# A change to a kernel

A Trainium2 kernel in raw Bass. Each change is traced through the code before it is run; then its result is given, and at the end why.

## The inputs

From the reference program:

~~~python
D_MODEL = 2048
BATCH = 1
SEQ = 256
DEPTH = 2
N_MEM = 256
EPS = 1e-6
N_EVEN = (DEPTH + 1) // 2
N_ODD = DEPTH // 2
SB_HEADS = 4
SB_HEAD_DIM = 256
SB_WIDTH = SB_HEADS * SB_HEAD_DIM
SB_BLOCK = 128
SB_MASK_VALUE = -1e4
POOL_WINDOWS = (2, 4, 8, 16)
POOL_GROUPS = len(POOL_WINDOWS)
POOL_WIDTH = D_MODEL - SB_WIDTH
POOL_GROUP_DIM = POOL_WIDTH // POOL_GROUPS
EVEN_IN = 3 * SB_WIDTH + POOL_WIDTH
GLA_HEADS = 4
GLA_KEY_DIM = D_MODEL // 2
GLA_VAL_DIM = D_MODEL
GLA_HK = GLA_KEY_DIM // GLA_HEADS
GLA_HV = GLA_VAL_DIM // GLA_HEADS
GLA_GATE_RANK = 16
GLA_GATE_NORMALIZER = 16.0
GLA_CHUNK = 64
ODD_IN = 2 * GLA_KEY_DIM + 2 * GLA_VAL_DIM + GLA_GATE_RANK
X_HEADS = 4
X_HEAD_DIM = D_MODEL // X_HEADS
D_FF = -(-8 * D_MODEL // (3 * 256)) * 256
kernel_name = "stickbreak_pool_gla_hybrid_trunk"
F32 = jnp.float32
_drawn_inputs = setup_inputs
def setup_inputs(seed: int = 0) -> dict:
    key = jax.random.key(seed)
    ks = jax.random.split(key, 20)
    def nrm(k, shape, fan_in):
        return jax.random.normal(k, shape, F32) * (fan_in ** -0.5)
    D = D_MODEL
    return {
        "x": jax.random.normal(ks[0], (BATCH, SEQ, D), F32),
        "mem": jax.random.normal(ks[1], (BATCH, N_MEM, D), F32),
        "norms": 1.0 + 0.1 * jax.random.normal(ks[2], (DEPTH, 6, D), F32),
        "mem_norm": 1.0 + 0.1 * jax.random.normal(ks[3], (D,), F32),
        "even_w_in": nrm(ks[4], (N_EVEN, D, EVEN_IN), D),
        "pool_w": nrm(ks[5], (N_EVEN, POOL_GROUPS, POOL_GROUP_DIM, POOL_GROUP_DIM), POOL_GROUP_DIM),
        "pool_scale": 1.0 + 0.1 * jax.random.normal(ks[6], (N_EVEN, POOL_WIDTH), F32),
        "even_w_out": nrm(ks[7], (N_EVEN, D, D), D),
        "odd_w_in": nrm(ks[8], (N_ODD, D, ODD_IN), D),
        "gla_gate_w": nrm(ks[9], (N_ODD, GLA_GATE_RANK, GLA_KEY_DIM), GLA_GATE_RANK),
        "gla_gate_b": 0.1 * jax.random.normal(ks[10], (N_ODD, GLA_KEY_DIM), F32),
        "gla_gnorm": 1.0 + 0.1 * jax.random.normal(ks[11], (N_ODD, GLA_HV), F32),
        "odd_w_out": nrm(ks[12], (N_ODD, GLA_VAL_DIM, D), GLA_VAL_DIM),
        "xattn_wq": nrm(ks[13], (DEPTH, D, D), D),
        "xattn_wk": nrm(ks[14], (DEPTH, D, D), D),
        "xattn_wv": nrm(ks[15], (DEPTH, D, D), D),
        "xattn_wo": nrm(ks[16], (DEPTH, D, D), D),
        "ffn_w_gate": nrm(ks[17], (DEPTH, D, D_FF), D),
        "ffn_w_up": nrm(ks[18], (DEPTH, D, D_FF), D),
        "ffn_w_down": nrm(ks[19], (DEPTH, D_FF, D), D_FF),
    }
def setup_inputs(seed=0):
    import zlib
    import numpy as np
    out = dict(_drawn_inputs(seed))
    spreads = {}
    factors = {}
    for name, (base, spread) in spreads.items():
        noise = np.random.default_rng([zlib.crc32(name.encode()), seed]).standard_normal(out[name].shape)
        drawn = base * np.exp(spread * noise) if base else spread * noise
        out[name] = __import__('jax').numpy.asarray(drawn.astype(out[name].dtype))
    for name, factor in factors.items():
        out[name] = (out[name] * factor).astype(out[name].dtype)
    return out
~~~

## The kernel

This version passes the check below. Parts that the changes do not touch are left out, as marked.

~~~python
from collections import namedtuple
from contextlib import ExitStack
import concourse.bass as bass
from concourse import mybir
F32 = mybir.dt.float32
F32R = mybir.dt.float32r
ALU = mybir.AluOpType
ACT = mybir.ActivationFunctionType
AX_X = mybir.AxisListType.X
P = 128
NB = 512
EPS = 1e-6
MASKED = -1e4
CHUNK = 2048
W_SLOTS = 4
HALF = CHUNK // 2
WIDE = 5
# ... lines 18 to 21 left out
def build(nc, x, mem, norms, mem_norm, even_w_in, pool_w, pool_scale, even_w_out, odd_w_in, gate_w,
          gate_b, gnorm, odd_w_out, wq, wk, wv, wo, w_gate, w_up, w_down, out):
    T, D = x.shape
    MT = T // P
    KT = D // P
    FF = w_gate.shape[2]
    FT = FF // P
    LAYERS = norms.shape[0]
    SBH, SBD = 4, 256
    SBW = SBH * SBD
    GH, GK, GV, CH = 4, 256, 512, 64
# ... lines 33 to 42 left out
        for summed in seven:
# ... lines 44 to 69 left out
    for l in range(LAYERS):
# ... lines 71 to 90 left out
        stage(f"pre_x{l}", rounds=2)
# ... lines 92 to 95 left out
        stage(f"x_out{l}", (False, True))
        stage(f"pre_ff{l}", rounds=2)
        stage(f"gu{l}", (False,) + (True,) * (STRIPS - 1), rounds=STRIPS, taken=False)
        stage(f"down{l}", rows=FT)
    TURNS = ["pre_x0", "pre_ff0", "pre_mix1", "pre_x1", "pre_ff1"]
    NORMS = [f"{n}{l}" for l in range(LAYERS) for n in ("pre_mix", "pre_x", "pre_ff")]
    POSTS = [f"{n}{l}" for l in range(LAYERS) for n in ("mix_out", "x_out", "down")]
# ... lines 103 to 109 stand in the diff
        return 16 * (RELOADS.index(name) + 1)
    def turn_counts(name, i):
        pl, k = (plan["gla_qk_end"], 0) if name == "gla_qk" and i else (plan[name], i)
        return pl["r"] + k, pl["rf"] + k
    def roots_until(pre):
        return 2 if pre == "mem_norm" else 4 + 4 * (TURNS.index(pre) + 1)
    def strip_of(name, i=0):
        return plan[name]["strips"][i]
    def sums_used(name, i):
        return strip_of(name, i).c + 6 + W_SLOTS
    def cut(w, s):
        return w.rearrange("(s k p) n -> s p k n", s=4, p=P)[s]
    with ExitStack() as ctx:
# ... lines 123 to 132 left out
        def sem(name):
            return ctx.enter_context(nc.semaphore(name))
        KB = 1024
# ... lines 136 to 140 left out
        xres = sb("xres", [MT, D])
# ... lines 142 to 147 left out
        pre_gain = place("pre_gain", [D], F32, stage_at)
        gain = place("gain", [D], F32, area + 48 * KB)
# ... lines 150 to 164 left out
        xg = place("xg", [MT, D], F32, area + 16 * KB)
        hx = place("hx", [MT, D], F32, area + 32 * KB)
# ... lines 167 to 205 left out
        rstd = sb("rstd", [MT])
# ... lines 207 to 211 left out
        half = sb("half", [8])
# ... lines 213 to 222 left out
        ps = ctx.enter_context(nc.psum_tensor("ps", [P, 8, NB], F32))
        kv_dram = nc.dram_tensor("kv_scratch", (LAYERS, 2, P, KT * T), F32, kind="Internal").ap()
        x_dram = nc.dram_tensor("x_scratch", (P, MT * D), F32, kind="Internal").ap()
# ... lines 226 to 228 left out
        snaps_added = sem("snaps_added")
        prod_done = sem("prod_done")
        mid_taken = sem("mid_taken")
        sums_done = sem("sums_done")
# ... lines 233 to 239 stand in the diff
        m0_done = sem("m0_done")
        bank_free = [sem(f"bank_free{i}") for i in range(8)]
        work_full = [None] * WORK + [sem(f"work_full{i}") for i in range(WORK, 8)]
        x_in = sem("x_in")
        x_again = sem("x_again")
# ... lines 245 to 260 left out
        down_done = sem("down_done")
        xs_ready = sem("xs_ready")
        x_final = sem("x_final")
        y_scaled = sem("y_scaled")
# ... lines 265 to 270 stand in the diff
        jit_done = sem("jit_done")
        z_done = sem("z_done")
        z_masked = sem("z_masked")
        l_done = sem("l_done")
# ... lines 275 to 301 left out
        def stepper(eng, s):
            n = [0]
            def then(ins):
                n[0] += 1
                ins.then_inc(s, 1)
                eng.wait_ge(s, n[0])
# ... lines 308 to 314 left out
        def last_quad(st):
            if st.g is None:
                return [[(2, 3, (m0_done, st.a + 2))], [(3, 3, (w_used, st.c + 8 + W_SLOTS))]]
            return [[(0, 2, (m0_done, st.a + 1)), (2, 3, (m0_done, st.a + 2))],
                    [(1, 2, (w_used, st.c + 9 + W_SLOTS)), (3, 3, (w_used, st.c + SUMMED + W_SLOTS))]]
        def last_rows(l):
            down, n0 = plan[f"down{l}"], 5 * l
            first = [(WORK + n, n, (down_done, n0 + n + 1)) for n in range(4)]
            if l < LAYERS - 1:
                done = (w_used, down["c"] + FT + W_SLOTS)
# ... lines 325 to 330 left out
        def _(sp):
            def load(n, src):
# ... lines 333 to 340 left out
                if n >= WIDE:
                    summed, count = slot_free[n - WIDE]
                    sp.wait_ge(add_done if summed else lo_done, count)
# ... lines 344 to 346 left out
                sp.dma_start(dst, src).then_inc(wide_full[n % WIDE], 16)
# ... lines 348 to 358 left out
            def memory(b):
                cols = slice(b * NB, (b + 1) * NB)
                sp.dma_start(memx[:, 0, cols], mem[0:P, cols]).then_inc(mem_in[b], 16)
# ... lines 362 to 372 left out
                    strips("gla_qk", odd_w_in)
                    strips("gla_v", odd_w_in, 2 * GH * GK)
                    strips("gla_r", odd_w_in, 2 * GH * GK + GH * GV)
                    strips("mix_out1", odd_w_out)
# ... lines 377 to 382 left out
            for i, (m, cols) in enumerate(out_parts):
                sp.wait_ge(x_final, i + 1)
                sp.dma_start(out[m * P:(m + 1) * P, cols], xres[:, m, cols]).then_inc(y_out, 16)
            sp.wait_ge(y_out, 16 * len(out_parts))
        @block.gpsimd
        def _(pool):
            then = stepper(pool, pool_step)
            def load_gain(row):
                pool.dma_start(gain[:], row.partition_broadcast(P)).then_inc(gain_in, 16)
            def load_pre_gain(row):
                pool.dma_start(pre_gain[:], row.partition_broadcast(P)).then_inc(pre_gain_in, 16)
# ... lines 394 to 396 left out
            nc.gpsimd.memset(half[:], -0.5).then_inc(consts_done, 1)
# ... lines 398 to 404 left out
            def roots(ms, dst=rstd):
                for m in ms:
                    n_roots[0] += 1
                    pool.wait_ge(var_done, n_roots[0])
                    nc.gpsimd.tensor_tensor(dst[:, m:m + 1], var[:, m:m + 1], half[:, 0:1], ALU.pow)\
# ... lines 410 to 413 left out
            def spill_x(xs):
                for m in range(MT):
                    pool.wait_ge(x_done, xs - 1 + m)
                    pool.dma_start(x_dram[:, m * D:(m + 1) * D], xres[:, m, :]).then_inc(x_kept, 16)
# ... lines 418 to 424 stand in the diff
            pool.wait_ge(h_done, 2)
            pool.wait_ge(work_full[7], plan[f"mk{LAYERS - 1}"]["rf"] + 2)
            for s_kv in kv_out:
# ... lines 428 to 453 left out
            for l in range(LAYERS):
                if l == 0:
                    load_pre_gain(norms[0, 2])
                    pool.wait_ge(w_used, sums_used("sb_vu", 1))
                    pool.dma_start(xres[:], x.rearrange("(m p) n -> p m n", p=P)).then_inc(x_again, 16)
                    pool.wait_ge(bank_free[7], plan["pool_map"]["r"] + 2)
                    load_gain(norms[0, 1])
                else:
# ... lines 462 to 468 left out
                            .then_inc(sc_done, 1)
                    pool.wait_ge(osq_done, 1)
                    nc.gpsimd.tensor_tensor(orstd[:], ovar[:], half[:], ALU.pow).then_inc(oroot_done, 1)
# ... lines 472 to 485 stand in the diff
                pool.dma_start(vx[:].rearrange("p m n -> p (m n)"), kv_dram[l, 1]).then_inc(kv_in, 16)
                pool.wait_ge(pv_done, 8 * (l + 1))
                load_pre_gain(norms[l, 4])
                load_gain(norms[l, 3])
                reload_x(f"x_out{l}", sums_used(f"x_out{l}", 1))
# ... lines 491 to 493 left out
                reload_x(f"gu{l}", sums_used(f"gu{l}", STRIPS - 1))
                if l < LAYERS - 1:
                    pool.wait_ge(work_full[7], plan[f"gu{l}"]["rf"] + STRIPS)
# ... lines 497 to 509 left out
        def _(act):
            then = stepper(act, act_step)
# ... lines 512 to 516 left out
            def hi(c, src):
                act.wait_ge(w_used, c + 1)
                nc.scalar.activation(w_hi[:, c % W_SLOTS, :], src, ACT.Copy).then_inc(hi_done, 2)
            def split(st, s):
                hi(st.c + s, landed(st.n + s))
            def split_halves(st, s):
                c = st.c + s
                act.wait_ge(w_used, c + 1)
                src = landed(st.n + s)
                for h in range(2):
                    part = slice(h * HALF, (h + 1) * HALF)
                    nc.scalar.activation(w_hi[:, c % W_SLOTS, part], src[:, part], ACT.Copy).then_inc(hi_done, 1)
            nothing = lambda: None
# ... lines 530 to 547 left out
            def rest8(st, before_6=nothing, before_7=nothing):
                split(st, 4)
                split(st, 5)
                before_6()
                split(st, 6)
                before_7()
                split(st, 7)
# ... lines 555 to 596 left out
            def token_hi(name):
                s_sum, s_hi, _ = sums_of(name)
                act.wait_ge(sums_done, SUM_STAGES.index(name) + 1)
# ... lines 600 to 633 left out
            def transposed(name, dst, nxt, before_5=nothing, second=nothing, scale=None, pre=None, at_lead=nothing,
                           before_8=nothing, before_9=nothing, at_end=nothing, behind_left=nothing):
                pl = plan[name]
                def first_use():
                    if scale is not None:
                        act.wait_ge(rstd_done, roots_until(pre))
# ... lines 640 to 682 left out
            def square_parts(m, last, junk=y):
                for b, n, done in last:
                    act.wait_ge(*done)
# ... lines 686 to 688 left out
            def turn(st, last, nxt, summed=False):
                early = len(last[1]) > 1
                square_parts(0, last[0])
                if summed:
                    split_halves(st, 0)
                    square_parts(1, last[1][:1])
                else:
                    square_parts(1, last[1][:early])
                    split_halves(st, 0)
                split_halves(st, 1)
                round_transposes(nxt, 0)
                split_halves(st, 2)
                square_parts(1, last[1][early:])
                split_halves(st, 3)
                round_transposes(nxt, 1)
                def new_x():
                    for m in range(MT):
                        xs_squared[0] += 1
                        act.wait_ge(x_done, xs_squared[0])
                        square_x(m)
                return new_x
            def output(name, st_next, nxt):
                st, st1 = plan[name]["strips"]
                rest8(st)
                left_squares = lambda: (square_banks([(0, 0)], 0), square_banks([(1, 0)], 1))
                def take_right():
                    for m in range(MT):
                        if m == 0:
                            act.wait_ge(m0_done, st.a + 2)
                        else:
                            act.wait_ge(w_used, st.c + 8 + W_SLOTS)
                        cols, bank = slice(NB, 2 * NB), ps[:, 2 + m, :]
                        nc.scalar.activation(y[:, m, cols], bank, ACT.Copy)
                        nc.scalar.activation(hx[:, m, cols], bank, ACT.Square, accum_out=ssq_part[:, m, 1:2])                            .then_inc(bank_free[2 + m], 1)
                if st1.g is None:
                    lead(st1, left_squares, lambda: (square_banks([(2, 1)], 0), square_banks([(3, 1)], 1)))
                    rest8(st1, before_7=lambda: (square_banks([(0, 2)], 0), square_banks([(1, 2)], 1)))
                else:
                    lead(st1, left_squares, take_right, lambda: token_hi(name))
                    rest11(st1, y[:, 0, 3 * NB:], y[:, 1, 3 * NB:])
                return turn(st_next, last_quad(st1), nxt, st1.g is not None)
# ... lines 730 to 751 left out
            first = strip_of("mk0")
# ... lines 753 to 789 left out
            for l in range(LAYERS):
# ... lines 791 to 822 left out
                else:
# ... lines 824 to 902 left out
                    nxt = strip_of("mix_out1")
# ... lines 904 to 914 left out
                late = output(f"mix_out{l}", strip_of(f"xq{l}"), f"pre_x{l}")
# ... lines 916 to 939 left out
                late = output(f"x_out{l}", strip_of(f"gu{l}"), f"pre_ff{l}")
                pl = plan[f"gu{l}"]
                gu = pl["strips"]
# ... lines 943 to 970 left out
                jit0 = l * FT
# ... lines 972 to 985 left out
                more = l < LAYERS - 1
                last = last_rows(l)
                if more:
                    late = turn(strip_of("gla_qk"), last, f"pre_mix{l + 1}")
# ... lines 990 to 993 left out
        def _(dve):
            then = stepper(dve, dve_step)
            def src_of(n):
                return wide[n % WIDE][:]
            def split(st, s, halves=None):
                c, at_slot = st.c + s, (st.c + s) % W_SLOTS
                src = src_of(st.n + s)
# ... lines 1001 to 1013 left out
            def add(out, a, b):
                nc.vector.tensor_tensor(out, a, b, ALU.add).then_inc(add_done, 1)
            def loaded(n):
                dve.wait_ge(wide_full[n % WIDE], 16 * (n // WIDE + 1))
            nothing = lambda: None
# ... lines 1019 to 1045 left out
            def rest8(st, before_5=nothing, before_7=nothing, before_6=nothing):
                split(st, 4)
                before_5()
                split(st, 5)
                before_6()
                split(st, 6)
                before_7()
                split(st, 7)
# ... lines 1054 to 1067 left out
            def snaps_to_banks(st, q_sb, p5_sb):
                dve.wait_ge(snap, 5 * st.g + 5)
                nc.vector.tensor_tensor(ps[:, 3, :], ps[:, 3, :], p5_sb, ALU.add).then_inc(snaps_added, 1)
                dve.wait_ge(w_used, st.c + 6 + W_SLOTS)
                nc.vector.tensor_tensor(ps[:, 2, :], ps[:, 2, :], q_sb, ALU.add).then_inc(snaps_added, 1)
# ... lines 1073 to 1084 left out
            def token_adds(name):
                s_sum = sums_of(name)[0]
                def first():
                    if name == "sb_qk":
                        dve.wait_ge(w_used, sums_used("mv1", 1))
# ... lines 1090 to 1096 left out
                def second():
# ... lines 1098 to 1103 left out
            def token_lo(name):
                s_sum, s_hi, s_lo = sums_of(name)
                dve.wait_ge(sums_hi, SUM_STAGES.index(name) + 1)
# ... lines 1107 to 1116 left out
            def gain_ready(kind=0):
                gains[kind] += 1
                dve.wait_ge((gain_in, pre_gain_in)[kind], 16 * gains[kind])
            def normed(m, src, g):
                nc.vector.scalar_tensor_tensor(out=y[:, m, :], in0=src[:, m, :], scalar=rstd[:, m:m + 1],
                                               in1=g[:], op0=ALU.mult, op1=ALU.mult).then_inc(h_done, 1)
# ... lines 1123 to 1135 left out
            def take_m1(st, q, dst, scale=None):
                def run():
                    dve.wait_ge(w_used, st.c + 4 * q + 4 + W_SLOTS)
                    src = ps[:, 2 * q + 1, :]
# ... lines 1140 to 1143 left out
            def transposed(name, dst, nxt, before_6=nothing, second=nothing, scale=None, at_lead=nothing,
                           before_7=nothing, before_9=nothing):
                pl, before_5 = plan[name], before_6
                for i, st in enumerate(pl["strips"]):
# ... lines 1148 to 1156 left out
                    if st.g is None:
                        first_sums, other_sums = token_adds(name)
# ... lines 1159 to 1166 left out
                    before_5 = take_last if i else lambda: (take_last(), second())
                return before_5
            def natural(st, dst, col, nxt, before_5=nothing, before_7=nothing, before_1=nothing, at_end=nothing,
                        scale=None, before_3=nothing):
                right = slice(col + NB, col + 2 * NB)
                if st.g is None:
                    rest8(st, before_5, take_m1(st, 0, dst[:, 1, col:col + NB], scale))
                    lead(nxt, before_1, take_m1(st, 1, dst[:, 1, right], scale))
                    at_end()
                    return
                rest11(st, before_5, before_7)
                lead(nxt, before_1, lambda: (before_3(), right_banks(st, (dst[:, 0, right], dst[:, 1, right]), scale)))
# ... lines 1179 to 1197 stand in the diff
                n_parts[0] += 1
                dve.wait_ge(part_done, n_parts[0])
# ... lines 1200 to 1206 stand in the diff
                                                ALU.mult, ALU.add).then_inc(var_done, 1)
                        n_roots[0] += 1
                    else:
                        then(nc.vector.tensor_reduce(ssq[:, m:m + 1], ssq_part[:, m, :], AX_X, ALU.add))
# ... lines 1211 to 1221 stand in the diff
                early = len(last[1]) > 1
                for k, (b, n, _) in enumerate(last[0]):
                    if summed and k == 0:
                        first_bank(0)
# ... lines 1226 to 1238 stand in the diff
                if summed:
                    first_bank(1)
                if known:
                    split(st, 1, (0, 1))
                rest_transposes(nxt, 0)
                if not known:
                    split(st, 1, (0, 1))
                    split(st, 2, (0, 1))
# ... lines 1247 to 1274 stand in the diff
                    def run():
                        for m in range(MT):
                            if m == 0:
# ... lines 1278 to 1322 stand in the diff
                    if scale is None:
                        dve.wait_ge(hi_ev, e0 + k + 1)
                        sl = slice(first_tile + 2 * k, first_tile + 2 * k + 2)
                        nc.vector.tensor_tensor(act_lo[:, sl, :], ps[:, b, :].rearrange("p (k t) -> p k t", t=T),
# ... lines 1327 to 1337 left out
            first = strip_of("mk0")
# ... lines 1339 to 1341 left out
            dve.sem_inc(bank_free[4], 1)
# ... lines 1343 to 1383 left out
            for l in range(LAYERS):
                if l == 0:
# ... lines 1386 to 1394 left out
                    def soft_plus():
                        dve.wait_ge(l_done, 1)
                        nc.vector.scalar_tensor_tensor(out=sp_t[:], in0=zs[:], scalar=0.0, in1=sp_t[:],
                                                       op0=ALU.max, op1=ALU.add).then_inc(sp_done, 1)
                    natural(vu_strips[0], vu, 0, vu_strips[1], take_k, band_less_one, soft_plus)
                    def log_weights():
                        for h in range(SBH):
# ... lines 1402 to 1405 left out
                            dve.sem_inc(bank_free[WORK + h], 1)
# ... lines 1407 to 1415 left out
                else:
                    def gate_rank():
# ... lines 1418 to 1429 left out
                        nc.vector.tensor_scalar(vec[:, 16:24], vec[:, 8:16], -1.0, None, ALU.mult).then_inc(gw_done, 1)
                    def rank_scaled():
# ... lines 1432 to 1435 left out
                        dve.sem_inc(bank_free[4], 1)
# ... lines 1437 to 1471 left out
                    def state_keys():
                        dve.wait_ge(e_done, 3)
                        nc.vector.tensor_tensor(kt_, kt_, flat(gla_e), ALU.mult).then_inc(e_used, 1)
# ... lines 1475 to 1510 left out
                    def normed_heads():
                        dve.wait_ge(oroot_done, 1)
                        dve.wait_ge(gnorm_in, 16)
                        for h in range(GH):
                            for m in range(MT):
                                cols = slice(h * GV, (h + 1) * GV)
# ... lines 1517 to 1525 left out
                    def last_gate(m):
                        times_gate(m, 1, slice(3 * NB, 4 * NB)).then_inc(o_done, 1)
                    dve.wait_ge(r_done, MT)
                    nxt = strip_of("mix_out1")
# ... lines 1530 to 1534 left out
                    split(nxt, 0)
                    first_gates(1)
                    split(nxt, 1)
                    rest_transposes("gla_t", 0)
                    split(nxt, 2)
                    last_gate(1)
# ... lines 1541 to 1548 stand in the diff
                    nc.vector.tensor_scalar(xs_less, rst, -XD ** -0.5, None, ALU.mult).then_inc(xs_ready, 1)
                take_q = transposed(f"xq{l}", qx, strip_of(f"x_out{l}"), late, second=score_scales)
                def largest(h):
                    dve.wait_ge(work_full[WORK + h], plan[f"x_s{l}"]["rf"] + 1)
                    then(nc.vector.tensor_reduce(xden[:, h, :], ps[:, WORK + h, :].rearrange("p (m t) -> p m t", t=T),
                                                 AX_X, ALU.max))
                    nc.vector.tensor_tensor(xmax[:, h, :], xden[:, h, :], xs_less, ALU.mult)\
                        .then_inc(max_done, MT)
                def shares(h):
                    dve.wait_ge(exp_done, (l * XH + h) * MT + 2)
                    then(nc.vector.reciprocal(xrec[:, h, :], xden[:, h, :]))
                    for m in range(MT):
                        nc.vector.tensor_scalar(px[:, h, m, :], px[:, h, m, :], xrec[:, h, m:m + 1], None, ALU.mult)\
# ... lines 1562 to 1571 left out
                largest(2)
                take_pt(1)
                shares(2)
                largest(3)
# ... lines 1576 to 1583 stand in the diff
                    dve.wait_ge(bank_free[m], gu[0].u + 2)
                    if m == 0:
                        dve.wait_ge(m0_done, gu[0].a + 2)
                    else:
                        dve.wait_ge(w_used, gu[0].c + 8 + W_SLOTS)
                    nc.vector.scalar_tensor_tensor(out=nat[:, 0, m, :], in0=ps[:, 2 + m, :],
                                                   scalar=rst[:, m:m + 1], in1=nat[:, 1, m, :],
                                                   op0=ALU.mult, op1=ALU.mult).then_inc(bank_free[2 + m], 1)
                def gather(i):
                    right_banks(gu[i], (q_sb[:], p5_sb[:]))
                    dve.wait_ge(work_full[7], pl["rf"] + i)
                    for m, up in enumerate((q_sb, p5_sb)):
                        dve.wait_ge(bank_free[m], gu[i].u + 2)
                        dve.wait_ge(bank_free[2 + m], gu[i].u + 2)
# ... lines 1598 to 1600 left out
                first_sums, other_sums = token_adds(f"gu{l}")
# ... lines 1602 to 1608 left out
                jit0 = l * FT
                def jit(s):
                    dve.wait_ge(jit_hi, jit0 + s + 1)
                    nc.vector.tensor_tensor(act_lo[:, s % 4, :], mid[:, s, :], act_hi[:, s % 4, :].bitcast(F32),
                                            ALU.subtract).then_inc(jit_done, 1)
# ... lines 1614 to 1618 left out
                    lo(down["c"] + s, src_of(down["n"] + s))
                more = l < LAYERS - 1
                for s in range(4, FT):
                    jit(s)
# ... lines 1623 to 1637 stand in the diff
                for m, banks in enumerate(last_rows(l)):
                    for b, n, _ in banks:
                        squared()
                        if n == 3:
                            then(nc.vector.tensor_reduce(ssq[:, m:m + 1], ssq_part[:, m, :], AX_X, ALU.add))
                            root(m)
                        ins = scaled_y(b, m, n)
                    then(ins)
                    root_ready()
                    for m_out, cols in out_parts:
                        if m_out == m:
                            nc.vector.scalar_tensor_tensor(out=xres[:, m, cols], in0=y[:, m, cols],
                                                           scalar=rstd[:, m:m + 1], in1=xres[:, m, cols],
                                                           op0=ALU.mult, op1=ALU.add).then_inc(x_final, 1)
        @block.tensor
        def _(pe):
            pe.sem_inc(w_used, W_SLOTS)
            for b in range(8):
                pe.sem_inc(bank_free[b], 1)
            def mm(dst, lhs, rhs, start=True, stop=True, loose=False):
                return nc.tensor.matmul(dst, lhs, rhs, start=start, stop=stop, skip_group_check=loose)
            def skip(b, pl, k=0):
                pe.wait_ge(bank_free[b], pl["r"] + k + 1)
                pe.sem_inc(bank_free[b], 1)
                pe.sem_inc(work_full[b], 1)
# ... lines 1663 to 1669 left out
            def quad_by_tile(st, q, ready=None, transpose_m=None, at_end=None):
                c, use = st.c + 4 * q, st.u + 1
                for m in range(MT):
                    pe.wait_ge(bank_free[2 * q + m], use)
                    for s in range(4):
# ... lines 1675 to 1680 left out
                        for parts in (HI_HI, LO_HI, HI_LO):
                            for k in range(4):
                                if m == 0 and k % 2 == 0 and parts is not LO_HI:
                                    pe.wait_ge(hi_done if parts is HI_HI else lo_done, 2 * (c + s) + k // 2 + 1)
                                last = part_of(4 * s + k, m, (c + s) % W_SLOTS, k, ps[:, 2 * q + m, :], parts)
                        if m == MT - 1:
                            last.then_inc(w_used, 1)
                        elif s == 3:
                            last.then_inc(m0_done, 1)
            def quad(st, q, after_first=None, ready=None):
# ... lines 1691 to 1693 left out
                for s in range(4):
# ... lines 1695 to 1699 left out
                    for ms in ((0, 1),) if s < 3 else ((0,), (1,)):
                        for parts in (HI_HI, LO_HI, HI_LO):
                            if parts is HI_LO:
                                pe.wait_ge(lo_done, 2 * (c + s + 1))
                            for k in range(4):
                                for m in ms:
                                    last = part_of(4 * s + k, m, (c + s) % W_SLOTS, k, ps[:, 2 * q + m, :], parts)
                        if ms == (0,):
                            last.then_inc(m0_done, 1)
                    last.then_inc(w_used, 1)
            def product(c, lhs, bank, start=False, lhs_lo=None):
                for a, w in ((lhs[0], w_hi), (lhs[1], w_hi), (lhs[0], w_lo)):
                    pe.wait_ge(lo_done if w is w_lo else hi_done, 2 * (c + 1))
                    if a is lhs[1] and lhs_lo is not None:
                        pe.wait_ge(*lhs_lo)
                    for k in range(4):
                        cols = slice(k * NB, (k + 1) * NB)
# ... lines 1717 to 1722 left out
            def strip11(st, name, after_0=None, after_3=None, after_9=None, after_6=None, after_7=None, at_end=None):
                c, snaps = st.c, 5 * st.g
                _, s_hi, s_lo = sums_of(name)
# ... lines 1726 to 1762 left out
                for j in range(7, SUMMED):
# ... lines 1764 to 1770 left out
                    if j == 9 and after_9 is not None:
                        after_9()
            def transpose_quad(name, i, q):
# ... lines 1774 to 1776 left out
                for k in range(4):
                    b = WORK + 2 * q + k // 2
                    if k % 2 == 0:
                        pe.wait_ge(bank_free[b], turns + 1)
                    for m in range(MT):
                        ins = nc.tensor.transpose(ps[:, b, (k % 2) * T + m * P:(k % 2) * T + (m + 1) * P],
# ... lines 1783 to 1793 stand in the diff
                                                      src[:, m, (4 * b + k) * P:(4 * b + k + 1) * P], ident[:])
# ... lines 1795 to 1801 stand in the diff
                    pe.wait_ge(bank_free[WORK + s], src["r"] + m + 2)
                quad_by_tile(pl["strips"][0], 0, ready, turned)
            def transposed(name, source=None, sums_at=None, after_first=None, inside=(None,) * 3):
                pl = plan[name]
                for i, st in enumerate(pl["strips"]):
                    def turned(q, i=i):
                        return lambda: transpose_quad(name, i, q)
                    if st.g is None:
# ... lines 1810 to 1815 left out
            def output(name, nxt, opened=False, ready=None):
                first, second = plan[name]["strips"]
                if not opened:
                    quad(first, 0, ready=ready)
                quad(first, 1)
                if second.g is None:
                    quad(second, 0)
                    quad_by_tile(second, 1, at_end=next_norm(nxt))
                else:
                    strip11(second, name, at_end=next_norm(nxt))
# ... lines 1826 to 1850 left out
            for l in range(LAYERS):
# ... lines 1852 to 2032 left out
                gu = pu["strips"]
# ... lines 2034 to 2054 left out
                jit0 = l * FT
# ... lines 2056 to 2082 left out
                for s in range(4, FT - 4):
                    row_ready(s)
                    for m in range(MT):
                        last = row(s, m)
# ... lines 2087 to 2090 left out
                for n in range(4):
                    for s in last_three:
                        if n == 0:
                            row_ready(s)
                        last = row(s, 0, ns=(n,))
                    last.then_inc(down_done, 1)
                if l == LAYERS - 1:
                    for n in range(4):
                        for s in last_four:
                            last = row(s, 1, ns=(n,))
                        last.then_inc(down_done, 1)
                    continue
                for s in last_four:
                    last = row(s, 1, ns=(0,))
# ... lines 2105 to 2130 left out
~~~

## The check

Each version is built for the chip and then run in the instruction-level simulator with its race detector on. The run must end, and the outputs must be finite and agree with the reference within bounds. A version can fail by a data race, a semaphore race, a deadlock, NaN or inf, wrong values, a read of memory that it has not written, or a refusal by the build. The simulator fills memory that was never written with NaN and refuses most reads of bytes that still belong to an earlier tile.

## Change 1, to the kernel above

~~~diff
--- before.py
+++ after.py
@@ -103,7 +103,7 @@
     SUM_STAGES = ["mk0", "sb_qk", "xq0", "x_out0", "gu0", "gla_qk", "mix_out1", "xq1", "x_out1", "gu1"]
     OUT_SUMMED = ["x_out0", "gla_qk", "mix_out1", "x_out1"]
     SPILLS = ["x_out0", "gu0", "gla_qk", "x_out1", "gu1"]
-    RELOADS = ["x_out0", "gu0", "gla_qk", "mix_out1", "x_out1", "gu1"]
+    RELOADS = ["x_out0", "gu0", "mix_out1", "x_out1", "gu1"]
     def kept_count(name):
         return 32 * (SPILLS.index(name) + 1)
     def back_count(name):
@@ -233,7 +233,7 @@
         sums_hi = sem("sums_hi")
         sums_ready = sem("sums_ready")
         x_kept = sem("x_kept")
-        x_back = sem("x_back")
+        x_back = [sem(f"x_back{m}") for m in range(MT)]
         hi_done = sem("hi_done")
         lo_done = sem("lo_done")
         w_used = sem("w_used")
@@ -265,6 +265,8 @@
         var_done = sem("var_done")
         rstd_done = sem("rstd_done")
         h_done = sem("h_done")
+        h_left = sem("h_left")
+        x_left = sem("x_left")
         x_done = sem("x_done")
         hi_ev = sem("hi_ev")
         jit_hi = sem("jit_hi")
@@ -418,7 +420,8 @@
             def reload_x(kept, used):
                 pool.wait_ge(x_kept, kept_count(kept))
                 pool.wait_ge(w_used, used)
-                pool.dma_start(xres[:].rearrange("p m n -> p (m n)"), x_dram).then_inc(x_back, 16)
+                for m in range(MT):
+                    pool.dma_start(xres[:, m, :], x_dram[:, m * D:(m + 1) * D]).then_inc(x_back[m], 16)
             roots([0, 1], rst_mem)
             load_gain(norms[0, 0])
             roots([0, 1])
@@ -472,14 +475,13 @@
                     pool.wait_ge(gnorm_used, 1)
                     load_gain(norms[1, 1])
                     load_pre_gain(norms[1, 2])
-                    reload_x("gla_qk", sums_used("gla_r", 1))
                     pool.wait_ge(o_done, MT)
                 for s_kv in kv_out:
                     pool.wait_ge(s_kv, 16)
                 if l:
                     reload_x("gla_qk", sums_used("mix_out1", 1))
                 turn_roots()
-                pool.wait_ge(h_done, 2 * NORMS.index(f"pre_x{l}") + 2)
+                pool.wait_ge(h_done, 2 * TURNS.index(f"pre_x{l}") + 4)
                 pool.dma_start(kx[:].rearrange("p k t -> p (k t)"), kv_dram[l, 0]).then_inc(kv_in, 16)
                 spill_x(2 * (3 * l + 1))
                 pool.wait_ge(w_used, sums_used(f"xq{l}", 1))
@@ -1179,19 +1181,16 @@
             def scaled_y(b, m, n):
                 cols = slice(n * NB, (n + 1) * NB)
                 return nc.vector.tensor_tensor(y[:, m, cols], ps[:, b, :], gain[:, cols], ALU.mult)
-            def scaled_h(b, m, n):
-                cols = slice(n * NB, (n + 1) * NB)
-                return nc.vector.tensor_tensor(hx[:, m, cols], ps[:, b, :], pre_gain[:, cols], ALU.mult)
-            def x_gained(m):
-                return nc.vector.tensor_tensor(xg[:, m, :], xres[:, m, :], pre_gain[:], ALU.mult)
-            def both_gains():
-                then(nc.vector.tensor_tensor(pre_gain[:], pre_gain[:], gain[:], ALU.mult))
-            def h_update(m):
-                nc.vector.scalar_tensor_tensor(out=hx[:, m, :], in0=hx[:, m, :], scalar=rstd[:, m:m + 1],
-                                               in1=xg[:, m, :], op0=ALU.mult, op1=ALU.add).then_inc(h_done, 1)
-            def x_update(m):
-                nc.vector.scalar_tensor_tensor(out=xres[:, m, :], in0=y[:, m, :], scalar=rstd[:, m:m + 1],
-                                               in1=xres[:, m, :], op0=ALU.mult, op1=ALU.add).then_inc(x_done, 1)
+            def new_x(m):
+                for half, done in ((slice(0, HALF), x_left), (slice(HALF, D), x_done)):
+                    nc.vector.scalar_tensor_tensor(out=xres[:, m, half], in0=y[:, m, half], scalar=rstd[:, m:m + 1],
+                                                   in1=xres[:, m, half], op0=ALU.mult, op1=ALU.add).then_inc(done, 1)
+            def new_h(m):
+                xs_done[0] += 1
+                for half, ready, done in ((slice(0, HALF), x_left, h_left), (slice(HALF, D), x_done, h_done)):
+                    dve.wait_ge(ready, xs_done[0])
+                    nc.vector.tensor_tensor(hx[:, m, half], xres[:, m, half], pre_gain[:, half], ALU.mult)\
+                        .then_inc(done, 1)
             n_parts = [0]
             xs_done = [0]
             def squared():
@@ -1200,7 +1199,7 @@
             def known_parts(m):
                 then(nc.vector.tensor_reduce(ssq[:, m:m + 1], ssq_part[:, m, 0:3], AX_X, ALU.add))
                 then(nc.vector.tensor_scalar(part[:, m:m + 1], ssq[:, m:m + 1], 1.0 / D, EPS, ALU.mult, ALU.add))
-            def turn(st, last, nxt, known=False, summed=False, x_ready=()):
+            def turn(st, last, nxt, known=False, summed=False, x_ready=((), ())):
                 def post_root(m):
                     if known:
                         nc.vector.tensor_scalar(var[:, m:m + 1], ssq_part[:, m, 3:4], 1.0 / D, part[:, m:m + 1],
@@ -1211,11 +1210,10 @@
                         root(m)
                 def free_bank(m, k):
                     b, n, _ = last[m][k]
-                    scaled_y(b, m, n).then_inc(bank_free[b], 1)
+                    then(scaled_y(b, m, n))
+                    dve.sem_inc(bank_free[b], 1)
                 def first_bank(m):
                     squared()
-                    b, n, _ = last[m][0]
-                    scaled_h(b, m, n)
                     free_bank(m, 0)
                     if summed:
                         known_parts(m)
@@ -1226,13 +1224,14 @@
                         continue
                     squared()
                     if k < len(last[0]) - 1:
-                        scaled_h(b, 0, n)
                         free_bank(0, k)
                 post_root(0)
-                then(scaled_h(b, 0, n))
+                free_bank(0, len(last[0]) - 1)
+                for ready in x_ready[0]:
+                    dve.wait_ge(*ready)
                 root_ready()
-                h_update(0)
-                free_bank(0, len(last[0]) - 1)
+                new_x(0)
+                new_h(0)
                 if early and not summed:
                     first_bank(1)
                 split(st, 0, (0, 1))
@@ -1247,28 +1246,22 @@
                 for _ in last[1][early:]:
                     squared()
                 post_root(1)
-                for b, n, _ in last[1][early:]:
-                    ins = scaled_h(b, 1, n)
-                then(ins)
+                for k in range(early, len(last[1])):
+                    free_bank(1, k)
                 if known:
                     split(st, 2, (0, 1))
+                for ready in x_ready[1]:
+                    dve.wait_ge(*ready)
                 root_ready()
-                h_update(1)
+                new_x(1)
+                new_h(1)
                 split(st, 3, (0, 1))
-                for k in range(early, len(last[1])):
-                    free_bank(1, k)
                 rest_transposes(nxt, 1)
-                for ready in x_ready:
-                    dve.wait_ge(*ready)
-                x_update(0)
-                xs_done[0] += 2
-                dve.wait_ge(x_done, xs_done[0] - 1)
-                x_update(1)
                 def late():
                     x_root(0)
                     x_root(1)
                 return late
-            def output(name, st_next, nxt, x_ready, x_again_ready=()):
+            def output(name, st_next, nxt, x_ready):
                 strips = plan[name]["strips"]
                 first, second = strips
                 def scale(i, q):
@@ -1278,45 +1271,31 @@
                                 dve.wait_ge(m0_done, strips[i].a + q + 1)
                             else:
                                 dve.wait_ge(w_used, strips[i].c + 4 * q + 4 + W_SLOTS)
-                            scaled_h(2 * q + m, m, 2 * i + q)
                             scaled_y(2 * q + m, m, 2 * i + q).then_inc(y_scaled, 1)
                     return run
-                def x_first():
-                    gain_ready(1)
-                    for f in x_ready:
-                        dve.wait_ge(*f)
-                    x_gained(0)
-                def x_second():
-                    x_gained(1)
-                    gain_ready()
-                    both_gains()
+                gain_ready(1)
                 if second.g is None:
-                    rest8(first, x_first, x_second)
+                    rest8(first, nothing, gain_ready)
                     lead(second, scale(0, 0), scale(0, 1))
                     rest8(second, before_7=scale(1, 0))
                     for m in range(MT):
                         dve.wait_ge(bank_free[m], second.u + 2)
                         dve.wait_ge(bank_free[2 + m], second.u + 1)
                         known_parts(m)
-                    return turn(st_next, last_quad(second), nxt, True)
+                    return turn(st_next, last_quad(second), nxt, True, x_ready=x_ready)
                 first_sums, other_sums = token_adds(name)
-                x_first()
-                then(x_gained(1))
-                def gains_ready():
-                    gain_ready()
-                    both_gains()
                 def scale_right():
                     for m in range(MT):
                         dve.wait_ge(bank_free[2 + m], second.u + 1)
                         cols = slice(NB, 2 * NB)
-                        then(nc.vector.tensor_tensor(hx[:, m, cols], y[:, m, cols], pre_gain[:, cols], ALU.mult))
                         nc.vector.tensor_tensor(y[:, m, cols], y[:, m, cols], gain[:, cols], ALU.mult)
-                rest8(first, first_sums, gains_ready, other_sums)
+                first_sums()
+                rest8(first, other_sums, gain_ready)
                 lead(second, scale(0, 0), nothing, lambda: token_lo(name))
                 rest11(second, before_7=scale_right, before_9=lambda: snaps_to_banks(second, y[:, 0, 3 * NB:], y[:, 1, 3 * NB:]))
                 for m in range(MT):
                     dve.wait_ge(bank_free[m], second.u + 1)
-                return turn(st_next, last_quad(second), nxt, True, True, x_again_ready)
+                return turn(st_next, last_quad(second), nxt, True, True, x_ready)
             def rest_tiles(name, banks, first_tile, scale=None):
                 e0 = hi_ev_at[name]
                 for k, b in enumerate(banks):
@@ -1541,8 +1520,8 @@
                     split(nxt, 3)
                     rest_transposes("gla_t", 1)
                 late = output(f"mix_out{l}", strip_of(f"xq{l}"), f"pre_x{l}",
-                              ((x_again, 16) if l == 0 else (x_back, back_count("gla_qk")),),
-                              ((x_back, back_count("mix_out1")),) if l else ())
+                              [((x_again, 16) if l == 0 else (x_back[m], back_count("mix_out1")),)
+                               for m in range(MT)])
                 def score_scales():
                     root_ready()
                     nc.vector.tensor_scalar(xs_scale, rst, XD ** -0.5, None, ALU.mult).then_inc(xs_ready, 1)
@@ -1576,8 +1555,8 @@
                 shares(3)
                 take_pt(3)
                 rest_tiles(f"x_pv{l}", [k % 4 for k in range(8)], 0)
-                late = output(f"x_out{l}", strip_of(f"gu{l}"), f"pre_ff{l}", (),
-                              ((x_back, back_count(f"x_out{l}")),))
+                late = output(f"x_out{l}", strip_of(f"gu{l}"), f"pre_ff{l}",
+                              [((x_back[m], back_count(f"x_out{l}")),) for m in range(MT)])
                 pl = plan[f"gu{l}"]
                 gu = pl["strips"]
                 def times_up(m):
@@ -1623,15 +1602,10 @@
                     lo(down["c"] + s, src_of(down["n"] + s))
                     if s == FT - 12:
                         gain_ready()
-                        dve.wait_ge(x_back, back_count(f"gu{l}"))
+                        for m in range(MT):
+                            dve.wait_ge(x_back[m], back_count(f"gu{l}"))
                     if more and s == FT - 12:
                         gain_ready(1)
-                        x_gained(0)
-                    if more and s == FT - 11:
-                        dve.wait_ge(jit_done, jit0 + 32)
-                        x_gained(1)
-                    if more and s == FT - 10:
-                        both_gains()
                 if more:
                     late = turn(strip_of("gla_qk"), last_rows(l), f"pre_mix{l + 1}")
                     continue
@@ -1783,11 +1757,14 @@
                                                   nat[:, q, m, k * P:(k + 1) * P], ident[:])
                     if k % 2:
                         ins.then_inc(work_full[b], 1)
-            def transposes(name, ready_sem, n0, src=hx):
+            def transposes(name, ready_sem, n0, src=hx, left_sem=None):
                 pl = plan[name]
                 def run(m):
-                    pe.wait_ge(ready_sem, n0 + m + 1)
                     for b in range(4):
+                        if b == 0 and left_sem is not None:
+                            pe.wait_ge(left_sem, n0 - 2 + m + 1)
+                        elif b == 2 or b == 0:
+                            pe.wait_ge(ready_sem, n0 + m + 1)
                         emptied(WORK + b, pl, m)
                         for k in range(4):
                             ins = nc.tensor.transpose(ps[:, WORK + b, k * P:(k + 1) * P],
@@ -1795,7 +1772,7 @@
                         ins.then_inc(work_full[WORK + b], 1)
                 return run
             def next_norm(pre):
-                return transposes(pre, h_done, 2 * NORMS.index(pre))
+                return transposes(pre, h_done, 2 * (TURNS.index(pre) + 1), hx, h_left)
             def opening(name, source, turned):
                 pl, src = plan[name], plan[source]
                 def ready(s, m):
~~~

### Trace

1. Hunks in order.
 - `RELOADS` drops "gla_qk": five entries.
 - `x_back` becomes one semaphore per m.
 - New semaphores `h_left`, `x_left`.
 - `reload_x` issues one DMA per m.
 - Pool loses the reload after gla_r. Its `h_done` wait is rewritten through `TURNS`.
 - DVE: `scaled_h`, `x_gained`, `both_gains`, `h_update`, `x_update` go. `new_x` and `new_h` work in halves on xres and hx.
 - `free_bank` uses `then` plus `sem_inc`.
 - `turn` moves the x waits ahead of `root_ready` and frees the m=1 banks earlier.
 - `output` drops the hx/xg work and calls `first_sums()` before split 4.
 - Callers pass per-m `x_ready`. The down stage waits both `x_back` and loses the xg steps.
 - PE `transposes` waits `h_left` for banks 0 and 1, `h_done` for 2 and 3.

2. Counts of `h_done`. `NORMS` is pre_mix0, pre_x0, pre_ff0, pre_mix1, pre_x1, pre_ff1; `TURNS` is the same without the first. So `2 * (TURNS.index(pre) + 1)` gives 2, 4, 6, 8, 10, equal to the old values. Pool's `2 * TURNS.index + 4` for pre_x0 is 4 and for pre_x1 is 10; the old form gave 2*1+2=4 and 2*4+2=10. Both agree.

3. Counts of `h_left`. Only `new_h` raises it, once per m per turn. PE waits `n0 - 2 + m + 1`: pre_x0 gives 1, 2; pre_mix1 gives 5, 6; pre_ff1 gives 9, 10. Five turns yield 10 increments. Do transposes b=0 and b=1 stay in the left half? Columns `(4 * b + k) * P` for b=0,1 run to 1023, and HALF is 1024. At b=2 PE waits `ready_sem`, n0+m+1. With `left_sem=None`, b=0 takes the `elif`, so other callers keep their wait.

4. `xs_done` rises by one in each `new_h`. First turn: `new_x(0)` brings `x_left` and `x_done` to 1, and both waits ask 1; m=1 asks 2. The last turn asks 9, 10. ACT's `xs_squared` and `spill_x` (xs=2 waits 1, 2) still match, since `x_done` rises twice a turn.

5. Does `x_done` cover the left half? It is attached to the right-half instruction only, while ACT and the spill read the whole row. Both halves are consecutive on DVE; the Trainium skill says that queue is strict FIFO, though the drain after each op is no visibility fence for a same-engine dependent read. The readers here are other engines, waiting for the completion of an instruction issued after the left one. The DVE's own read in `new_h` waits on `x_left` and `x_done` explicitly. It holds.

6. RAW into `new_x`. The last y quarter is written through `then`. The earlier quarters precede later `then` waits. In `scale_right` the second multiply has no wait, but `known_parts` follows with two. rstd is covered by `root_ready()`, xres by the x_ready loop. In a known turn `post_root` is followed by `then` in `free_bank`, so nothing stale is consumed.

7. `free_bank`: `then` waits for completion, and only then does the sequencer run `dve.sem_inc(bank_free[b], 1)`. A bare sequencer increment alone would be unsafe; the wait inside `then` closes that. ACT's read of the bank is finished because `squared()` came first. Bank indices:
 - Known, not summed: early False, `range(0,1)` frees one.
 - Summed: `first_bank(1)` plus `range(1,2)`.
 - Down turn: `first_bank(1)` plus 1..3.
 - m=0: the loop frees all but the last, then `free_bank(0, len - 1)`.
 Each bank is freed once, as before.

8. Reloads. Order in pool: x_out0, gu0, mix_out1 (called with kept "gla_qk"), x_out1, gu1. `x_back[m]` reaches 16, 32, 48, 64, 80, matching `back_count`. Kept counts use `SPILLS`, unchanged. DVE waits each reload before a later one can be issued, so one semaphore per m never has two DMAs in flight. The down stage waits both m, so the final update is covered too.

9. Could the earlier x wait deadlock? For pre_x1, pool issues the reload before `turn_roots()`, needing `w_used` at mix_out1 strip 1 chunk 6. PE gets there before the last quad, which DVE's `squared()` needs anyway. For x_out, `reload_x` follows `load_gain`; lines 491 to 493 are left out, but nothing shown makes reload depend on this turn. For layer 0, `x_again` is issued after sb_vu. No cycle is seen.

10. Removed wait: mix_out1's `first_sums` formerly followed `x_back` for "gla_qk", which implied gla_r's sums were used. If the sums share memory with xres, does PE still read gla_r's? DVE has already split mix_out1 chunks 0..3. The hi half of chunk c'+3 waits `w_used` c'+4, meaning chunk c'-1, the last of gla_r, is done. The old prefetched x is no longer consumed before the later reload. Lines 1090 to 1103 are left out, so their own waits cannot be checked.

11. Overwriting of pre_gain. `new_h(1)` now reads it later than `scaled_h` did. Could an evacuation of the next strip's m=0 tile land on the stage area first? In `quad_by_tile` m=0 needs `lo_done` of s=3, and `split(st, 3)` comes after `new_h(1)`. The next DMA into pre_gain in pre_x's layer follows pool's wait on `h_done` for both rows. The unmodified pre_gain is now the wanted operand, with `both_gains` gone.

12. xres WAR. `new_h` reads xres; sums or a reload come later. PE transposes wait `h_left` and `h_done`, and `w_used` at the sums stages follows them, so reload is ordered. hx: ACT writes junk into quarter 1 in `take_right`, followed by `bank_free[2+m]`, which DVE waits in `scale_right`. kx is loaded after `h_done`; xg has no reader now. In layer 0's down stage hx and y are written only in the turn, after every jit on DVE; the dropped `jit_done` wait belonged to xg.

13. Gains. `gain_ready(1)` is called once per output and once in layer 0's down stage, `gain_ready()` once per output, once in each layer's down stage and once in `x_normed(0)`, matching the loads. For mix_out0 it moves ahead of split 4; `load_pre_gain(norms[0, 2])` is issued at layer start. `rest8(first, other_sums, gain_ready)` binds before_5 and before_7, and first_sums precedes other_sums.

14. Arithmetic. (y*rstd + x)*pre_gain equals the old hx formula. Operands are F32 SBUF, or one PSUM input, legal for DVE. The name `half` is a loop local.

15. Weighing: the riskiest access is the DVE sum write for mix_out1 without the old reload wait, closed by the slot wait `act.wait_ge(w_used, c + 1)` behind the preceding splits. Next is the whole-row read on `x_done`, closed by DVE order. No fault was found; hidden token_adds lines leave some risk. The forecast is a pass.

Verdict before the run: it passes the check (chance of passing: 82 in 100).

### Result

The version failed with a data race.

~~~text
RaceCondition: Single-core race (core 0)
READ(act_lo_59) without proper synchronization with prior op WRITE(act_lo_59) which is DVE instruction #960, but this READ is only synchronized with DVE instructions through #957.
Prior Instruction I-6916 : DVE TensorTensor wait:S[hi_ev]>=66 out=[dt.float32r@act_lo_59_set+1152:[[4096, 128], [256, 4], [1, 128]]] in=[dt.float32@ps_set+2560:[[4096, 128], [1, 512]], dt.float32@act_hi_58_set+1152:[[4096, 128], [256, 4], [1, 128]]] op=AluOpType.subtract  update:S[bank_free5]++1
Current Instruction I-6924 : DVE TensorTensor out=[dt.float32@s_sum_x_99_set+1024:[[2048, 128], [1, 512]]] in=[dt.float32@act_hi_58_set+1152:[[4096, 128], [256, 4], [1, 128]], dt.float32@act_lo_59_set+1152:[[4096, 128], [256, 4], [1, 128]]] op=AluOpType.add 
~~~

## Trying a fix

DVE #960 (I-6916) subtracts bank 5 into `act_lo` from offset 1152: tiles 4 to 7, columns of m=1. That fits `rest_transposes("gla_t", 1)`, called just before `output` for mix_out1. I-6924, likely the first sum that reads them, follows on DVE, synchronized only through #957. Queue order does not make this read safe. Before the change, `then(x_gained(1))` waited for a DVE instruction behind those writes; the change deleted it and called `first_sums()` at once. One repair is a wait for DVE's own completion behind the last transpose. Split 4 supplies one without a dummy instruction: PE's waits show that chunk c brings `lo_done` to `2 * (c + 1)`, so `2 * (first.c + 5)` includes it. The shared `output` covers both x_out stages too.

~~~diff
--- before.py
+++ after.py
@@ -1290,6 +1290,8 @@
                         cols = slice(NB, 2 * NB)
                         nc.vector.tensor_tensor(y[:, m, cols], y[:, m, cols], gain[:, cols], ALU.mult)
-                first_sums()
-                rest8(first, other_sums, gain_ready)
+                def sums_after_split():
+                    dve.wait_ge(lo_done, 2 * (first.c + 5))
+                    first_sums()
+                rest8(first, sums_after_split, gain_ready, other_sums)
                 lead(second, scale(0, 0), nothing, lambda: token_lo(name))
                 rest11(second, before_7=scale_right, before_9=lambda: snaps_to_banks(second, y[:, 0, 3 * NB:], y[:, 1, 3 * NB:]))
~~~

The wait passes only once split 4, issued behind every `act_lo` write of the stage, has completed, so the sums read settled tiles. Sums and gain return to their old hooks. The count is the one PE uses; left-out `lo` lines could differ, giving a stall or a weak wait. A later turn also lost its `x_done` wait behind `rest_transposes`, but likely the same code already ran clean in layer 0. A pass is likelier than not. Chance of passing: 77 in 100.

The patched version passed the check.

The pass confirms that the wait together with the move behind split 4 removes the reported race; the patched version was not run on a chip. It cures the fault: `lo_done` at `2 * (first.c + 5)` needs the completion of DVE work issued behind the transposes. It gives up the sums' place ahead of split 4. Only the two sums went back to their old hooks: the `gain_ready` call kept its place before split 7 in the change too. No run tested the wait apart from the move back. The printed code shows no other place to mend.

## Why change 1 failed

The rule comes from the message and the code: a DVE read of bytes that an earlier DVE instruction wrote needs a wait covering that write or an explicit drain between the two.

Before the change, the wait inside `then(...)` gave that cover, and the first adds came only after split 4.

Chip (not run): the Trainium skill measures stale same-engine reads between consecutive DVE ops and says one intervening op removes them. Banks 6 and 7 are likely evacuated in between, so for this pair likely only the checker objects.

The trace in hindsight. Step 10 went wrong. It looked at the early `first_sums()` only for the sums overwriting memory still in use and closed on the slot wait. It never asked who wrote the adds' inputs.

Step 13 noted that "first_sums precedes other_sums" and checked only that order, not the move from after split 4 to before it. Step 6 applied the same-engine read-after-write rule to `new_x`, not to the adds. No step listed the completion wait that went with `x_gained(1)`, though `token_lo` and the name `token_adds` point to sums over the activation tiles.

Step 15 then took the sum write as the riskiest access, closed it with the slot wait and found no fault, which was false. Its other point, that DVE order closes the whole-row read on `x_done`, holds.

To carry over. When a change deletes a `then(...)` or moves a block earlier on the same Vector queue, list every earlier write on that engine that the block reads and find the wait or explicit drain that now covers each. Queue order does not count.
